# A change to a kernel

A Trainium2 kernel in raw Bass. Each change is traced through the code before it is run; then its result is given, and at the end why.

## The inputs

From the reference program:

~~~python
D_MODEL = 1024
BATCH = 1
SEQ = 512
DEPTH = 1
GRID_W = 64
CTX_LEN = 256
MIX_W = D_MODEL
NA_HEADS = 8
NA_HEAD_DIM = 64
NA_W = NA_HEADS * NA_HEAD_DIM
NA_KH = 8
NA_KW = 16
SGU_GROUPS = 8
SGU_W = MIX_W - NA_W
SGU_GROUP_DIM = SGU_W // SGU_GROUPS
SGU_CHUNK = 128
IN_COLS = 3 * NA_W + 2 * SGU_W
N_GROUPS = 4
EXPERTS_PER_GROUP = 4
N_EXPERTS = N_GROUPS * EXPERTS_PER_GROUP
TOP_K = 2
D_EXPERT = D_MODEL // 2
N_MOD = 6
EPS = 1e-6
DEPTH_2 = 2
D_MIX = D_MODEL
D_CONV = D_MIX // 4
D_LRU = D_MIX // 4
D_ATTN = D_MIX // 2
CONV_KERNEL = 31
LRU_HEADS = 4
LRU_HEAD_DIM = D_LRU // LRU_HEADS
LRU_CONV = 4
LRU_C = 8.0
HEAD_DIM = 64
N_Q_HEADS = D_ATTN // HEAD_DIM
N_KV_HEADS = 2
GQA_REP = N_Q_HEADS // N_KV_HEADS
KV_DIM = N_KV_HEADS * HEAD_DIM
WINDOW = 128
BLOCK = 128
REL_BUCKETS = 32
REL_MAX_DIST = 128
D_FF = 2816
ALPHA = (2.0 * DEPTH_2) ** 0.25
BETA = (8.0 * DEPTH_2) ** -0.25
LN_EPS = 1e-5
D_IN = 2 * D_CONV + 2 * D_LRU + D_ATTN + 2 * KV_DIM
def setup_inputs(seed=0):
    out = dict(first_inputs(seed))
    for name, value in second_inputs(seed + 1).items():
        if name != "x":
            out[name + "_2"] = value
    return out
def setup_inputs(seed=0):
    import zlib
    import numpy as np
    out = dict(_drawn_inputs(seed))
    spreads = {}
    factors = {'q_gain': 8.0,
     'k_gain': 8.0,
     'rpb': 8.0,
     'sgu_ln': 200.0,
     'sgu_b': 200.0,
     'out_gain': 16.587,
     'rg_b': 200.0,
     're_b': 200.0,
     'conv_dw_b_2': 8.0,
     'conv_ln_g_2': 3.138,
     'conv_ln_b_2': 8.0,
     'lru_conv_b_2': 3.857,
     'lru_ba_2': 64.0,
     'lru_bx_2': 31.638,
     'attn_sinks_2': 23.436,
     'rg_w': 2.889,
     're_w': 3.533,
     'w1': 2.746,
     'rel_bias_2': 2.782}
    for name, (base, spread) in spreads.items():
        noise = np.random.default_rng([zlib.crc32(name.encode()), seed]).standard_normal(out[name].shape)
        drawn = base * np.exp(spread * noise) if base else spread * noise
        out[name] = __import__('jax').numpy.asarray(drawn.astype(out[name].dtype))
    for name, factor in factors.items():
        out[name] = (out[name] * factor).astype(out[name].dtype)
    return out
~~~

## The kernel

This version passes the check below. Parts that the changes do not touch are left out, as marked.

~~~python
import concourse.bass as bass
from concourse import mybir
from contextlib import ExitStack
import numpy as np
import math
f32 = mybir.dt.float32
f32r = mybir.dt.float32r
ALU = mybir.AluOpType
ACT = mybir.ActivationFunctionType
AX = mybir.AxisListType
ds = bass.ds
P = 128
SEQ = 512
D = 1024
KC = D // P
TB = SEQ // P
HALF = 512
LAYERS = 2
D_FF = 2816
FC = D_FF // P
# ... lines 21 to 29 left out
CONV_K = 31
LRU_K = 4
LRU_C = 8.0
QH = 8
BAND = 2 * P
NEG = -1e30
REL_BUCKETS = 32
REL_MAX_DIST = 128
DIST = 3 * P
# ... lines 39 to 43 left out
GRID = 64
KW = 16
RP = 2 * GRID - 1
NDR = 15
WCOLS = 32
QCOLS = 16
# ... lines 50 to 53 left out
D_EXP = 512
# ... lines 55 to 59 left out
    def __init__(self, at, pairs=0):
        self.at, self.pairs, self.slot = at, pairs, at % 2
# ... lines 62 to 65 left out
class DistanceRows:
    def __init__(self, nc, room, sem, A, PS):
        self.nc, self.A, self.PS = nc, A, PS
        self.rows = nc.dram_tensor("dist_rows", [QH, P, DIST], f32, kind="Internal").ap()
        self.bucket_hot, self.relb = room[0:32, 0, 0:DIST], room[0:32, 0, DIST:DIST + QH]
        self.mask, self.by_dist = room[:, 0, HALF:HALF + DIST], room[:, 1, 0:DIST]
        self.wide = room[0:32, 1, HALF:HALF + P]
        self.loaded, self.widened, self.product, self.ready, self.stored = [sem("dist_" + n) for n in ("loaded", "widened", "product", "ready", "stored")]
# ... lines 74 to 94 left out
def shared(nc, ctx):
    S = Shared()
    sb = lambda n, shape, dt=f32: ctx.enter_context(nc.sbuf_tensor(n, shape, dt))
    sem = lambda n: ctx.enter_context(nc.semaphore(n))
    S.xtok = sb("xtok", [P, TB, D])
    S.xT_hi = sb("xT_hi", [P, KC, SEQ], f32r)
    S.xT_lo = sb("xT_lo", [P, KC, SEQ], f32r)
    S.raw = sb("w_raw", [P, 4, D])
    S.whi = sb("w_part_hi", [P, 2, D], f32r)
    S.wlo = sb("w_part_lo", [P, 2, D], f32r)
    S.ident = sb("identity", [P, P])
    S.PS = ctx.enter_context(nc.psum_tensor("PS", [P, 8, 512], f32))
    S.w_loaded = [sem("w_loaded0"), sem("w_loaded1")]
    S.w_hi, S.w_lo, S.w_used = sem("w_hi_ready"), sem("w_lo_ready"), sem("w_used")
    return S
def first_block(nc, ctx0, S, A, stop=None):
    xtok, xT_hi, xT_lo, raw, whi, wlo, ident, PS = S.xtok, S.xT_hi, S.xT_lo, S.raw, S.whi, S.wlo, S.ident, S.PS
# ... lines 112 to 114 left out
    def sem(n):
        own_sems.append(nc.alloc_semaphore(n))
        return own_sems[-1]
# ... lines 118 to 303 left out
        kc, of_ctx = i % KC, i // KC
# ... lines 305 to 316 left out
    def modulate_dve(dve, i):
# ... lines 318 to 324 left out
        nc.vector.tensor_tensor(lo, full, hi.bitcast(f32), ALU.subtract).then_inc(rd1, 1)
# ... lines 326 to 328 left out
    late = ((3, 0.0), (4, 1.0), (5, 0.0), (2, 0.0))
# ... lines 330 to 348 left out
    with nc.Block() as block:
# ... lines 350 to 389 left out
        def _(pe):
# ... lines 391 to 394 left out
            for n in range(N_WIN):
# ... lines 396 to 409 left out
                if kp == 0 and g >= 2:
                    pe.wait_ge(evac1, g - 1)
                    pe.wait_ge(s_out, 2 + min(g - 2, len(late)))
# ... lines 413 to 474 left out
        def _(dve):
# ... lines 476 to 536 left out
            def late_row(n):
                s = LATE_TURN[n]
                dve.wait_ge(s_wide, 2 + s + 1)
                dve.wait_ge(s_brow, 32 + 16 * len(late))
# ... lines 541 to 583 left out
    S.distance_rows = DistanceRows(nc, raw, sem, A, PS)
# ... lines 585 to 593 left out
    def value_rows(queue, b):
        for j in range(2):
            src = bass.AP(v_rows.tensor, (4 * j * GRID + W_FROM[b]) * HALF, [[GRID * HALF, 4], [HALF, WCOLS], [1, HALF]])
            queue.dma_start(v_win[b][:, j * HALF:(j + 1) * HALF], src).then_inc((s_vw, s_vp)[b // 2], 16)
# ... lines 598 to 600 left out
    with nc.Block() as block:
# ... lines 602 to 622 left out
        def _(sp):
# ... lines 624 to 631 left out
            sp.dma_start(ys[MIN_BLOCKS * P:, :].rearrange("(j p) d -> p j d", p=P),
                         vs[:, 0:2, :].rearrange("p a n -> p (a n)").unsqueeze(1).to_broadcast([P, MAX_BLOCKS - MIN_BLOCKS, D])).then_inc(s_zd, 16)
# ... lines 634 to 636 left out
        def _(pe):
            def scores(u):
# ... lines 639 to 647 left out
                for i in range(2):
                    b, bank = u % 2 * 2 + i, u % 2 * 2 + i
# ... lines 650 to 705 left out
        def _(act):
# ... lines 707 to 722 left out
            for u in range(PAIRS_):
# ... lines 724 to 728 left out
                nc.scalar.activation(pT[:, u % 2, 0, :, :].rearrange("p j q -> p (j q)"), PS[:, 4, :], ACT.Copy).then_inc(a_pt, 1)
# ... lines 730 to 732 left out
                if u == TB:
                    act.drain()
                    nc.scalar.activation(ssum[:, 0:TB], ssum[:, 0:TB], ACT.Sqrt, bias=eps6[:, 0:1], scale=1.0 / HALF).then_inc(sgr, 1)
        @block.vector
        def _(dve):
# ... lines 738 to 758 left out
            def finish(u):
                h = u // 2
                dve.wait_ge(a_o, u + 1)
                at = u % 2 * 2
                V.tensor_tensor(ona[:, at:at + 2, h * HD:(h + 1) * HD], PS[:, 6 + u % 2, 0:2 * P].rearrange("p (b d) -> p b d", d=P)[:, :, h % 2 * HD:(h % 2 + 1) * HD],
                                dn[:, u % 4, :].unsqueeze(2).to_broadcast([P, 2, HD]), ALU.mult).then_inc(a_oo, 1)
# ... lines 765 to 799 left out
    s_sr, tr5, hi5, rd5 = [sem("mrg_" + n) for n in ("root", "tr", "hi", "ready")]
# ... lines 801 to 808 left out
    with nc.Block() as block:
        @block.gpsimd
        def _(pool):
            nc.gpsimd.memset(sqb[:, 0:2, :], 0.0).then_inc(s_z2, 1)
            pool.wait_ge(s_z2, 1)
            pool.dma_start(xs_rows.rearrange("(j p) d -> p j d", p=P),
                           sqb[:, 0:2, :].rearrange("p a n -> p (a n)").unsqueeze(1).to_broadcast([P, MAX_BLOCKS + 1, D])).then_inc(s_xsz, 16)
# ... lines 816 to 825 left out
        def _(act):
            def turn(i):
# ... lines 828 to 833 left out
                nc.scalar.activation(xT_hi[:, kc, :], PS[:, 4 + i % 4, :], ACT.Copy, scale=out_gT[:, kc:kc + 1]).then_inc(hi5, 1)
# ... lines 835 to 843 left out
            nc.scalar.activation(ssum[:, 0:TB], ssum[:, 0:TB], ACT.Sqrt, bias=eps6[:, 0:1], scale=1.0 / HALF).then_inc(s_sr, 1)
# ... lines 845 to 855 left out
        def _(dve):
            V = nc.vector
            def turn(i):
# ... lines 859 to 864 left out
                V.tensor_tensor(xT_lo[:, kc, :], tmp[:, i % 2, :], xT_hi[:, kc, :].bitcast(f32), ALU.subtract).then_inc(rd5, 1)
# ... lines 866 to 937 left out
    slots = sb(moe, "slots", [P, 2, TB])
# ... lines 939 to 943 left out
    late = sb(moe, "late_constants", [P, 32])
# ... lines 945 to 958 left out
    xs_tok = sb(moe, "slot_tokens", [P, D])
    flat_hi, flat_lo = (t[:, :, :].rearrange("p k n -> p (k n)").rearrange("p (s n) -> p s n", n=D) for t in (xT_hi, xT_lo))
    def part(flat, more, s):
# ... lines 962 to 965 left out
    e_hi, e_lo, e_used, e_sc, e_xs, e_xt, e_xh, e_xl, e_sl, e_hd, e_tr, e_hh, e_hl, e_y, e_st, e_all = [
        sem("ex_" + n) for n in ("hi", "lo", "used", "rows_scattered", "rows_loaded", "rows_tr", "rows_hi", "rows_lo", "silu", "hid", "tr",
                                 "hT_hi", "hT_lo", "y", "store", "all_stored")]
    e_half, e_half_hi, e_half_lo = [sem("ex_first_half_" + n) for n in ("tr", "hi", "lo")]
# ... lines 970 to 980 left out
        near, last = [engine.value_load(plan[0:1, at:at + 1], min_val=EXPERTS - 2, max_val=MAX_BLOCKS) for at in (26, 25)]
# ... lines 982 to 984 left out
    def expert_lo(t):
        nc.vector.wait_ge(e_hi, t.done)
        nc.vector.tensor_tensor(e_wlo(t.slot), e_raw(t.slot), e_whi(t.slot).bitcast(f32), ALU.subtract).then_inc(e_lo, 1)
    def scatter(i):
        k, b = i // TB, i % TB
        nc.gpsimd.indirect_dma_start(out=xs_rows[:, :], out_offset=bass.IndirectOffsetOnAxis(ap=slot_i[:, k, b:b + 1], axis=0), in_=hf[:, b, :], in_offset=None).then_inc(e_sc, 16)
# ... lines 991 to 994 left out
    hf_hi, hf_lo = sb(rt, "h_ffn_hi", [P, TB, D], f32r), sb(rt, "h_ffn_lo", [P, TB, D], f32r)
    in_first = sb(rt, "first_slots_hot", [P, TB, P], f32r)
    rw = sb(rt, "router_w", [P, KC, 20])
    rbT = sb(rt, "router_b", [20, 1])
    lower = sb(rt, "before", [P, P])
    ones = sb(rt, "ones_rt", [P, P])
    first4 = sb(rt, "first4", [P, 4])
    jrow = sb(rt, "block_numbers", [P, P])
    lgT = sb(rt, "logitsT", [20, SEQ])
# ... lines 1004 to 1006 left out
    r1 = sb(rt, "r1", [P, 4, TB])
    r16 = sb(rt, "r16", [P, 8, TB, 16])
    unit16 = sb(rt, "ones_row", [P, 16])
    cnt = sb(rt, "counts", [P, 6, 16])
    jk = sb(rt, "slot_constants", [P, 2, 16])
    over = sb(rt, "over", [P, 16, 3])
# ... lines 1013 to 1020 stand in the diff
        sp.dma_start(rbT[0:4, :], A["rg_b"][0].unsqueeze(1)).then_inc(q_ld, 16)
        sp.dma_start(rbT[4:20, :], A["re_b"][0].rearrange("g e -> (g e)").unsqueeze(1)).then_inc(q_ld, 16)
        for n in range(FIRST - 2):
            load_up(sp, n, slice(0, 1), n)
        for n in range(RAW - FIRST):
            load_up(sp, FIRST + n, slice(1, 2), n)
        sp.wait_ge(q_n, TB)
# ... lines 1028 to 1030 left out
    def router_pool(pool):
# ... lines 1032 to 1034 left out
        pool.drain().then_inc(q_x, 1)
        pool.wait_ge(q_slots, 1)
        for i in range(5):
            scatter(i)
    def router_act(act):
        def expert_hi(n):
            t = At(0, n)
            act.wait_ge(e_ld[t.slot % RAW], t.loads)
            nc.scalar.activation(e_whi(t.slot), e_raw(t.slot), ACT.Copy).then_inc(e_hi, 1)
        for kc in range(0, KC, 2):
            act.wait_ge(q_tr, kc + 1)
            nc.scalar.activation(hfT[:, kc, :], PS[:, kc, :], ACT.Copy).then_inc(q_ev, 1)
        for b in range(TB):
            act.wait_ge(q_n, b + 1)
            nc.scalar.activation(hf_hi[:, b, :], hf[:, b, :], ACT.Copy).then_inc(q_hh, 1)
        act.wait_ge(q_lgT, 1)
        nc.scalar.activation(lgT[:, :], PS[0:20, 0, :], ACT.Identity, bias=rbT[:, 0:1]).then_inc(q_lgT_out, 1)
        for n in range(3):
            expert_hi(n)
        act.wait_ge(q_e1, 2)
        nc.scalar.activation(r1[:, 2, :], r1[:, 1, :], ACT.Exp).then_inc(q_e2, 1)
        nc.scalar.activation(r80[:, 5, 0:TB, :], r80[:, 4, 0:TB, :], ACT.Exp).then_inc(q_e2, 1)
        for n in range(3, PART):
            expert_hi(n)
        for h in range(2):
            act.wait_ge(q_in, h + 1)
            nc.scalar.activation(xs_tok[:, h * HALF:(h + 1) * HALF], PS[:, 6 + h, :], ACT.Copy).then_inc(q_xs, 1)
    def router_pe(pe):
        for b in range(TB):
            pe.wait_ge(q_n, b + 1)
            for kc in range(KC):
                last = nc.tensor.transpose(PS[:, kc, b * P:(b + 1) * P], hf[:, b, kc * P:(kc + 1) * P], ident[:, :])
                if b == TB - 1:
                    last.then_inc(q_tr, 1)
        pe.wait_ge(q_ld, 96)
        for kc in range(KC):
            pe.wait_ge(q_ev_v if kc % 2 else q_ev, kc // 2 + 1)
            last = nc.tensor.matmul(PS[0:20, 0, :], rw[:, kc, :], hfT[:, kc, :], start=kc == 0, stop=kc == KC - 1)
        last.then_inc(q_lgT, 1)
        pe.wait_ge(q_lgT_out, 1)
        for b in range(TB):
            last = nc.tensor.transpose(PS[:, 1, b * 20:(b + 1) * 20], lgT[:, b * P:(b + 1) * P], ident[0:20, 0:20])
        last.then_inc(q_lg, 1)
        pe.wait_ge(q_x, 1)
        pe.wait_ge(q_m, 1)
        masks = r16[:, 2, :, :].rearrange("p b n -> p (b n)")
        nc.tensor.matmul(PS[:, 4, 0:TB * 16], ones[:, :], masks, start=True, stop=True)
# ... lines 1082 to 1092 stand in the diff
        dr = dve.drain
        V.reciprocal(ssum[:, 0:TB], ssum[:, 0:TB])
        dr()
        def scaled(b):
            STT(hf[:, b, :], xtok[:, b, :], ssum[:, b:b + 1], scf_row, ALU.mult, ALU.mult)
        def shifted(b):
            TT(hf[:, b, :], hf[:, b, :], shf_row, ALU.add).then_inc(q_n, 1)
        scaled(0)
        for b in range(TB):
            dr()
# ... lines 1103 to 1105 left out
        for kc in range(1, KC, 2):
            dve.wait_ge(q_tr, kc + 1)
            V.tensor_copy(hfT[:, kc, :], PS[:, kc, :]).then_inc(q_ev_v, 1)
        dve.wait_ge(q_ld, 96)
        TS(jk[:, 0, :], jrow[:, 0:16], float(P), None, ALU.mult)
        TS(jk[:, 1, :], jrow[:, 0:16], -float(P), float(P * (EXPERTS - 1)), ALU.mult, ALU.add)
        TS(jmore[:, 0, :], jrow[:, 0:24], -float(EXPERTS), None, ALU.add)
        STT(jmore[:, 1, :], jrow[:, 0:24], float(EXPERTS), jrow[:, 0:24], ALU.is_lt, ALU.mult)
        for b in range(TB):
            dve.wait_ge(q_hh, b + 1)
            TT(hf_lo[:, b, :], hf[:, b, :], hf_hi[:, b, :].bitcast(f32), ALU.subtract)
        four = lambda a: a.unsqueeze(2).to_broadcast([P, SETS, 4])
        lg, hot_1, hot_2, work = [r80[:, k, :, :] for k in range(4)]
        top_1, top_2, gap, which = [top[:, k, :] for k in range(4)]
# ... lines 1120 to 1131 left out
        dve.wait_ge(q_lg, 1)
# ... lines 1133 to 1140 left out
        for k, hot in ((0, hot_1), (1, hot_2)):
# ... lines 1142 to 1145 left out
        dr().then_inc(q_m, 1)
        by_set = lambda t: t.rearrange("p (b s) -> p b s", b=TB)
        TT(r80[:, 5, 0:TB, :], by_set(gap)[:, :, 1:5], hot_g, ALU.mult)
        TT(r80[:, 4, 0:TB, :], of_group(lg)[:, :, 0:4], by_set(top_1)[:, :, 0:1].to_broadcast([P, TB, 4]), ALU.subtract).then_inc(q_e1, 1)
        dr()
        V.tensor_reduce(r1[:, 1, :], r80[:, 5, 0:TB, :], AX.X, ALU.add).then_inc(q_e1, 1)
        dve.wait_ge(q_rk, 1)
# ... lines 1153 to 1159 left out
        TT(cnt[:, 0, :], earlier[:, 3, :], of_block[:, 3, :], ALU.add)
        TT(r16[:, 5, :, :], PS[:, 5, 0:TB * 16].rearrange("p (b n) -> p b n", b=TB), earlier, ALU.add)
        dr()
        TT(over[:, :, :], cnt[:, 0, :].unsqueeze(2).to_broadcast([P, 16, 3]), jk[:, 0, 1:4].unsqueeze(1).to_broadcast([P, 16, 3]), ALU.is_gt)
        dr()
        V.tensor_reduce(cnt[:, 1, :], over[:, :, :], AX.X, ALU.add)
        TT(r16[:, 6, :, :], r16[:, 5, :, :], jk[:, 0, :].unsqueeze(1).to_broadcast([P, TB, 16]), ALU.add)
        dr()
        V.tensor_tensor_scan(cnt[:, 2, :], unit16[:, :], cnt[:, 1, :], 0.0, ALU.mult, ALU.add)
        dr()
        TT(cnt[:, 3, :], cnt[:, 2, :], cnt[:, 1, :], ALU.subtract)
        dr()
        STT(cnt[:, 4, :], cnt[:, 3, :], float(P), jk[:, 1, :], ALU.mult, ALU.add)
        dr()
        STT(r16[:, 7, :, :], r16[:, 5, :, :], float(P), cnt[:, 4, :].unsqueeze(1).to_broadcast([P, TB, 16]), ALU.is_ge, ALU.mult)
        dr()
        TT(r16[:, 6, :, :], r16[:, 6, :, :], r16[:, 7, :, :], ALU.add)
        dr()
        TT(r16[:, 0:2, :, :].rearrange("p k b n -> p k (b n)"), r16[:, 0:2, :, :].rearrange("p k b n -> p k (b n)"),
           r16[:, 6, :, :].rearrange("p b n -> p (b n)").unsqueeze(1).to_broadcast([P, 2, TB * 16]), ALU.mult)
        dr()
        V.tensor_reduce(slots[:, :, :].rearrange("p k b -> p (k b)"), r16[:, 0:2, :, :].rearrange("p k b n -> p (k b) n"), AX.X, ALU.add)
        dr()
        V.tensor_copy(slot_i[:, :, :], slots[:, :, :]).then_inc(q_slots, 1)
# ... lines 1184 to 1189 stand in the diff
        dr()
        STT(bjf[:, 0:24], bjf[:, 0:24], float(EXPERTS - 1), jmore[:, 1, :], ALU.min, ALU.add)
        for at, more in ((24, 0), (25, 1), (26, 2)):
            TS(bjf[:, at:at + 1], cnt[:, 2, 15:16], float(EXPERTS - more), None, ALU.add)
        dr()
        TS(bjf[:, 0:24], bjf[:, 0:24], float(EXPERTS - 1), None, ALU.min)
        dr()
        V.tensor_copy(plan[:, 0:27], bjf[:, 0:27]).then_inc(q_plan, 1)
        base, late_slot, pos = late[:, 0:1], late[:, 8:12], late[:, 12:16]
        TS(base, cnt[:, 2, 15:16], float(P), float(P * (EXPERTS - 1)), ALU.mult, ALU.add)
        TT(late_slot, slots[:, 0, :], slots[:, 1, :], ALU.max)
        dr()
        TT(pos, late_slot, base.to_broadcast([P, TB]), ALU.subtract)
        TT(late[:, 16:24].rearrange("p (k b) -> p k b", k=2), slots[:, :, :], base.unsqueeze(2).to_broadcast([P, 2, TB]), ALU.is_ge)
        for n in range(2):
            expert_lo(At(0, n))
        dve.wait_ge(q_e2, 2)
        V.tensor_reduce(r1[:, 1, :], r80[:, 5, 0:TB, :], AX.X, ALU.add)
        TS(r1[:, 3, :], r1[:, 2, :], 1.0, None, ALU.add)
        dr()
        TT(r1[:, 3, :], r1[:, 3, :], r1[:, 1, :], ALU.mult)
        dr()
# ... lines 1212 to 1217 stand in the diff
    ex = ExitStack()
    KE = D_EXP // P
    sb(ex, "line_pad_rows", [P, 48])
    yb = sb(ex, "y_buf", [P, D])
    xs_hi = sb(ex, "rows_T_hi", [P, KC, P], f32r)
    xs_lo = sb(ex, "rows_T_lo", [P, KC, P], f32r)
    sl = sb(ex, "silu_e", [P, D_EXP])
    hid = sb(ex, "hidden_e", [P, D_EXP])
# ... lines 1226 to 1228 left out
    in_lastT = sb(ex, "last_slots_hotT", [P, SEQ], f32r)
    XS, HT = (xs_hi, xs_lo), (hT_hi, hT_lo)
    l_hot, l_tr, l_hotT = sem("last_hot"), sem("last_hot_turned"), sem("last_hot_ready")
    def experts_sp(sp, first_tile):
        router_sp(sp)
        def rows(j):
            sp.dma_start(xs_tok[:, :], xs_rows[ds(j * P, P), :]).then_inc(e_xs, 16)
        for n in range(RAW - FIRST, FIRST):
            wait_lo(sp, At(0, n - RAW + FIRST))
            load_up(sp, FIRST + n, slice(1, 2), n)
# ... lines 1239 to 1250 stand in the diff
                wait_lo(sp, At(j, n, 1))
                load_up(sp, FIRST + n, ds(e, 1), n)
                if n == 3:
                    sp.wait_ge(e_xt, j)
                    rows(j)
# ... lines 1256 to 1259 left out
        sp.wait_ge(e_xt, n_blocks)
        rows(n_blocks)
# ... lines 1262 to 1270 left out
    def experts_pool(pool):
        router_pool(pool)
        for i in range(5, 2 * TB):
            scatter(i)
        G = nc.gpsimd
# ... lines 1276 to 1281 stand in the diff
        G.tensor_tensor(is_late, is_late, gates[:, :, :], ALU.mult)
        pool.drain()
        G.tensor_tensor(shift, shift, slots[:, :, :], ALU.add)
        G.tensor_tensor(g_last, is_late[:, 0, :], is_late[:, 1, :], ALU.add)
# ... lines 1286 to 1304 stand in the diff
            wait_lo(pe, t)
            for kk in range(2):
                kc = n % 4 * 2 + kk
                last = product(PS[:, 2 + n // 4, :], XS, (slice(None), kc), (e_whi(t.slot), e_wlo(t.slot)), (slice(None), slice(kk * D_EXP, (kk + 1) * D_EXP)), kc == 0, kc == KC - 1)
            last.then_inc(e_used, 1)
        def down(t, k):
            wait_lo(pe, t)
            for h in range(2):
                last = product(PS[:, 6 + h, :], HT, (slice(None), k), (e_whi(t.slot), e_wlo(t.slot)), (slice(None), slice(h * HALF, (h + 1) * HALF)), k == 0, k == KE - 1)
            last.then_inc(e_used, 1)
        def hidden_T(n):
            for k in range(KE):
                last = nc.tensor.transpose(PS[:, 4, k * P:(k + 1) * P], hid[:, k * P:(k + 1) * P], ident[:, :])
            last.then_inc(e_tr, 1)
        pe.wait_ge(q_plan, 1)
# ... lines 1320 to 1325 stand in the diff
            up(At(0, n))
            if n == 5:
                rows_T(2, True)
        with pe.Fori(1, n_blocks) as j:
            pe.wait_ge(e_hd, j + 1)
# ... lines 1331 to 1344 left out
        for b in range(TB):
            last = nc.tensor.transpose(PS[:, 5, b * P:(b + 1) * P], in_last[:, b, :], ident[:, :])
# ... lines 1347 to 1349 left out
        for h in range(2):
            for k in range(KE):
# ... lines 1352 to 1354 left out
                last = product(PS[:, 6 + h, :], HT, (slice(None), k), (e_whi(t.slot), e_wlo(t.slot)), (slice(None), slice(h * HALF, (h + 1) * HALF)), k == 0, k == KE - 1)
            last.then_inc(e_used, KE // 2)
    def experts_act(act):
        router_act(act)
        def send(n):
            act.wait_ge(e_y, n + 1)
            act.dma_start(ys[ds(n * P - P, P), :], yb[:, :]).then_inc(e_st, 16)
        def hi(t):
            act.wait_ge(e_ld[t.slot % RAW], t.loads)
            if not (t.first and t.n < PART):
                act.wait_ge(e_used, t.free)
            nc.scalar.activation(e_whi(t.slot), e_raw(t.slot), ACT.Copy).then_inc(e_hi, 1)
        def rows_hi(n):
            act.wait_ge(e_xt, n)
            nc.scalar.activation(xs_hi[:, :, :].rearrange("p k n -> p (k n)"), PS[:, 0:2, :].rearrange("p a n -> p (a n)"), ACT.Copy).then_inc(e_xh, 1)
        def hidden_hi(n):
            act.wait_ge(e_tr, n)
            nc.scalar.activation(hT_hi[:, :, :].rearrange("p k n -> p (k n)"), PS[:, 4, :], ACT.Copy).then_inc(e_hh, 1)
        def silu(n, t):
            act.wait_ge(e_used, t.done)
            act.wait_ge(e_hd, n)
            nc.scalar.activation(sl[:, :], PS[:, 2, :], ACT.Silu).then_inc(e_sl, 1)
        for h in range(2):
# ... lines 1378 to 1383 stand in the diff
            hi(At(0, n))
        def turn(j, first):
            hi(At(j, 0))
            hi(At(j, 1))
# ... lines 1388 to 1391 left out
            act.wait_ge(e_used, At(j, 7, 1).done)
            rows_hi(j + 1)
# ... lines 1394 to 1411 left out
        nc.scalar.activation(in_lastT[:, :], PS[:, 5, :], ACT.Copy).then_inc(l_hotT, 1)
        act.wait_ge(e_used, Near(11).done)
    def experts_dve(dve):
        router_dve(dve)
        V = nc.vector
        lo = expert_lo
        def rows_lo(n):
            dve.wait_ge(e_xh, n)
            V.tensor_tensor(xs_lo[:, :, :].rearrange("p k n -> p (k n)"), PS[:, 0:2, :].rearrange("p a n -> p (a n)"), xs_hi[:, :, :].rearrange("p k n -> p (k n)").bitcast(f32), ALU.subtract).then_inc(e_xl, 1)
        def hidden(n, t):
            dve.wait_ge(e_sl, n)
            dve.wait_ge(e_used, t.done)
            V.tensor_tensor(hid[:, :], sl[:, :], PS[:, 3, :], ALU.mult).then_inc(e_hd, 1)
        def hidden_lo(n):
            dve.wait_ge(e_hh, n)
            V.tensor_tensor(hT_lo[:, :, :].rearrange("p k n -> p (k n)"), PS[:, 4, :], hT_hi[:, :, :].rearrange("p k n -> p (k n)").bitcast(f32), ALU.subtract).then_inc(e_hl, 1)
        def rows_out(n, done):
            dve.wait_ge(e_used, done)
            dve.wait_ge(e_st, 16 * n)
            V.tensor_tensor(yb[:, :], PS[:, 6:8, :].rearrange("p a n -> p (a n)"), gf_row[:, :], ALU.mult).then_inc(e_y, 1)
        V.sem_inc(e_st, 16)
        V.sem_inc(e_y, 1)
        V.sem_inc(e_hd, 1)
        for h in range(2):
            dve.wait_ge(*((e_half_hi, 1) if h == 0 else (e_xh, 1)))
# ... lines 1437 to 1443 stand in the diff
        Near, Last, before_last = tail(dve)
        def turn(j, first):
            for n in range(5 if first else 2):
                lo(At(j, n))
# ... lines 1448 to 1461 left out
        hidden(n_blocks, Near(7))
        rows_out(before_last, Near(11).done)
        hidden_lo(n_blocks)
        lo(Last(2))
# ... lines 1466 to 1472 stand in the diff
    def finish():
        nc.clear_and_free_semaphores(own_sems)
        nc.all_engine_barrier()
    S.finish_first = finish
# ... lines 1477 to 1483 left out
CUT = SEQ // 2
# ... lines 1485 to 1492 left out
def second_block(nc, ctx, S, A, out):
    xtok, xT_hi, xT_lo, ident, PS = S.xtok, S.xT_hi, S.xT_lo, S.ident, S.PS
    whi, wlo = S.whi, S.wlo
    def sem(n):
        return ctx.enter_context(nc.semaphore(n))
    def sb(c, n, shape, dt=f32):
        return c.enter_context(nc.sbuf_tensor(n, shape, dt))
    flat = lambda t: t.rearrange("p a n -> p (a n)")
# ... lines 1501 to 1507 left out
    def split_hi(t):
# ... lines 1509 to 1511 left out
        nc.scalar.activation(t.hi, raw[t.n % 4], ACT.Copy).then_inc(w_hi, 1)
    def split_lo(t):
        nc.vector.wait_ge(w_hi, t.made)
        nc.vector.tensor_tensor(t.lo, raw[t.n % 4], t.hi.bitcast(f32), ALU.subtract).then_inc(w_lo, 1)
# ... lines 1516 to 1532 left out
    def ffn_tile(s, k, h=None, tail=None, turns=0):
# ... lines 1534 to 1536 left out
        if k < 2 * UP_HEAD:
            at = FC - 12 + 2 * (k - 2)
# ... lines 1539 to 1597 left out
    def sums(b, h):
        at = xtok[:, b, h * HALF:(h + 1) * HALF]
# ... lines 1600 to 1615 left out
    def ln_finish_dve(dve, s, half, rows_done=None):
        at = slice(2 * half, 2 * half + 2)
# ... lines 1618 to 1631 left out
    def transposes(pe, s, half):
        if s:
            pe.wait_ge(ln_done, 2 * (s - 1) + half + 1)
        else:
            pe.wait_ge(rows_in, 2 * half + 2)
        for kc in (0, 4, 1, 5, 2, 6, 3, 7):
# ... lines 1638 to 1640 left out
    def turn_act(act, s, half, kc):
# ... lines 1642 to 1646 left out
        nc.scalar.activation(xT_hi[:, kc, cols], src, ACT.Copy).then_inc(xT_hi_ready, 1)
    def turn_dve(dve, s, half, kc):
# ... lines 1649 to 1651 left out
        nc.vector.tensor_tensor(xT_lo[:, kc, cols], src, xT_hi[:, kc, cols].bitcast(f32), ALU.subtract).then_inc(xT_ready, 1)
# ... lines 1653 to 1655 left out
    rows_in, consts_set = sem("rows_added"), sem("constants_set")
# ... lines 1657 to 1665 left out
    def ffn(s):
# ... lines 1667 to 1669 left out
        with ExitStack() as c:
# ... lines 1671 to 1695 left out
            with nc.Block() as block:
# ... lines 1697 to 1707 left out
                def _(sp):
# ... lines 1709 to 1721 left out
                    if final:
                        rows = out[0].rearrange("(b p) d -> p b d", p=P)
                        for b in range(TB):
                            sp.wait_ge(rows_final, b + 1)
                            sp.dma_start(rows[:, b, :], xtok[:, b, :]).then_inc(stored, 16)
                        sp.wait_ge(stored, 16 * TB)
                @block.scalar
                def _(act):
                    def unit(w):
# ... lines 1731 to 1735 left out
                        nc.scalar.activation(h_hi[:, ds(w.i, 1), w.cols], hsum[:, w.two:w.two + 1, 0:w.width], ACT.Copy).then_inc(f["h_hi_ready"], 1)
                    if s == 0:
# ... lines 1738 to 1740 left out
                        for h in range(2):
                            act.wait_ge(last_y, h + 1)
                            nc.scalar.activation(y_hi[h], S.last_rows[h][:, :], ACT.Copy).then_inc(last_y_hi, 1)
# ... lines 1744 to 1783 left out
                def _(dve):
                    V = nc.vector
                    def unit(w):
                        dve.wait_ge(f["silu_done"], w.done)
                        dve.wait_ge(w_used, w.up)
                        V.scalar_tensor_tensor(hsum[:, w.two, 0:w.width], silu[:, w.two, 0:w.width], 0.5, PS[:, 2 * w.two + 1, 0:w.width], ALU.mult, ALU.mult).then_inc(f["sum_done"], 1)
                        dve.wait_ge(f["h_hi_ready"], w.done)
                        V.tensor_tensor(h_lo[:, ds(w.i, 1), w.cols], hsum[:, w.two:w.two + 1, 0:w.width], h_hi[:, ds(w.i, 1), w.cols].bitcast(f32), ALU.subtract).then_inc(f["h_ready"], 1)
                    def added(b):
# ... lines 1793 to 1803 stand in the diff
                    def last_rows_lo(h):
                        dve.wait_ge(last_y_hi, h + 1)
                        V.tensor_tensor(y_lo[h], S.last_rows[h][:, :], y_hi[h].bitcast(f32), ALU.subtract).then_inc(last_y_ready, 1)
                    if s == 0:
                        ring_done, half_done = S.experts_dve(dve)
                        last_rows(0)
                        dve.wait_ge(S.e_used, ring_done)
# ... lines 1811 to 1829 stand in the diff
                        split_lo(T(2))
                        split_lo(T(3))
                        ln_finish_dve(dve, s - 1, 1)
                    unit(Unit(0))
# ... lines 1834 to 1876 left out
                def _(pe):
# ... lines 1878 to 1889 left out
                    if s == 0:
# ... lines 1891 to 1897 left out
                        pe.wait_ge(S.in_lastT_ready, 1)
# ... lines 1899 to 1945 left out
    def mixer(s):
# ... lines 1947 to 1950 left out
        with ExitStack() as c:
# ... lines 1952 to 1999 left out
            with nc.Block() as block:
# ... lines 2001 to 2026 left out
                def _(pe):
                    def unit(u):
# ... lines 2029 to 2032 left out
                        if u >= 4:
                            pe.wait_ge(m["evac"], E + u - 3)
# ... lines 2035 to 2046 left out
                    pe.wait_ge(m["evac"], E + 15)
# ... lines 2048 to 2070 left out
                def _(act):
                    def evacuate(u):
# ... lines 2073 to 2093 left out
                        op.then_inc(m["evac"], 1)
# ... lines 2095 to 2113 left out
                    for u in range(12, N_MIN + 6):
# ... lines 2115 to 2124 left out
                        if u == 17:
                            act.wait_ge(m["v_turned"], l + 1)
                            nc.scalar.activation(vt[:, :, :].rearrange("p b n -> p (b n)"), PS[:, 4, :], ACT.Copy).then_inc(m["vt_out"], 1)
# ... lines 2128 to 2144 left out
                def _(dve):
# ... lines 2146 to 2158 left out
                    def gated(half):
                        at = slice(half * CUT, (half + 1) * CUT)
                        rows = glu[:, :, CONV_K - 1 + at.start:CONV_K - 1 + at.stop]
                        dve.wait_ge(m["evac"], E + 6 * half + 4)
                        V.tensor_tensor(rows, rows, sig[:, :, at], ALU.mult)
                        dve.drain()
                    def tap(k, half=None):
                        at = slice(0, SEQ) if half is None else slice(half * CUT, (half + 1) * CUT)
                        for ch in range(2):
                            rows = glu[:, ch, at.start + k:at.stop + k]
# ... lines 2169 to 2173 left out
                    def qk_lo(n):
                        w = Unit(n + 7)
                        dve.wait_ge(m["evac"], E + w.u + 1)
# ... lines 2177 to 2208 left out
                    for k in range(EARLY_TAPS, CONV_K - PE_TAPS):
# ... lines 2210 to 2224 left out
                        if 12 <= k < 12 + LRU_K:
                            tap_l = k - 12
                            if tap_l == 0:
                                dve.wait_ge(m["evac"], E + 12)
# ... lines 2229 to 2243 left out
            with nc.Block() as block:
# ... lines 2245 to 2252 left out
                def _(pe):
                    def scores(u):
                        p, at = u % 2, 2 * (u % 2)
                        if u >= 2:
                            pe.wait_ge(m["scores_read"], U + u - 1)
                        for b in range(TB):
                            k0 = P if b == 0 else 0
                            out, rows, keys = PS[:, at + b // 2, b % 2 * BAND + k0:(b % 2 + 1) * BAND], slice(b * P, (b + 1) * P), slice(b * P - P + k0, (b + 1) * P)
# ... lines 2261 to 2303 left out
                def _(act):
                    for u in range(QH + 1):
# ... lines 2306 to 2314 left out
                        if u >= 1:
# ... lines 2316 to 2318 left out
                            nc.scalar.activation(pT[:, (u - 1) % 2, 1, :, :], PS[:, 5, :].rearrange("k (b q) -> k b q", q=P), ACT.Copy).then_inc(m["pt_out1"], 1)
# ... lines 2320 to 2325 left out
                        if u == 5:
                            act.wait_ge(m["scan_out"], l + 1)
                            nc.scalar.activation(xT_hi[:, 2:4, :], xc[:, :, :], ACT.Copy).then_inc(m["y_hi"], 1)
# ... lines 2329 to 2331 left out
                def _(dve):
# ... lines 2333 to 2354 left out
                    def normalised(u):
                        dve.wait_ge(m["o_done"], U + u + 1)
                        h = u // 2 + 4 * (u % 2)
                        V.tensor_tensor(o_tok[:, :, h * HD:(h + 1) * HD], PS[:, 6 + u % 2, :].rearrange("q (b d) -> q b d", d=P)[:, :, u % 2 * HD:(u % 2 + 1) * HD],
                                        dsum[:, u % 4, :].unsqueeze(2).to_broadcast([P, TB, HD]), ALU.mult).then_inc(m["o_out"], 1)
# ... lines 2360 to 2396 left out
            with nc.Block() as block:
# ... lines 2398 to 2403 left out
                def _(act):
                    for kc in range(4):
                        act.wait_ge(m["otr_done"], l * 4 + kc + 1)
                        nc.scalar.activation(xT_hi[:, 4 + kc, :], PS[:, kc, :], ACT.Copy).then_inc(m["y_hi"], 1)
# ... lines 2408 to 2412 left out
                    nc.scalar.activation(xT_hi[:, 0:2, :], sq[:, :, :], ACT.Copy).then_inc(m["silu_out"], 1)
# ... lines 2414 to 2422 left out
                def _(dve):
                    for kc in range(4):
                        dve.wait_ge(m["y_hi"], l * 5 + kc + 2)
                        nc.vector.tensor_tensor(xT_lo[:, 4 + kc, :], PS[:, kc, :], xT_hi[:, 4 + kc, :].bitcast(f32), ALU.subtract).then_inc(m["y_ready"], 1)
# ... lines 2427 to 2433 left out
                    nc.vector.tensor_tensor(xT_lo[:, 0:2, :], sq[:, :, :], xT_hi[:, 0:2, :].bitcast(f32), ALU.subtract).then_inc(m["conv_ready"], 1)
# ... lines 2435 to 2493 left out
def constants():
    i = np.arange(P)
    at = np.arange(3 * P)
# ... lines 2497 to 2512 left out
def laid_out(inputs):
# ... lines 2514 to 2522 left out
    rows = np.full((8, NDR, RP + 1), NEG, np.float32)
    rows[:, :, GRID - KW:GRID + KW - 1] = g("rpb")[0]
    qr, qc, kr, kc = np.ogrid[0:NB_ROWS, 0:QCOLS, 0:NB_ROWS, 0:WCOLS]
    def window(b):
        start = np.clip(QCOLS * b + qc - KW // 2, 0, GRID - KW)
        col = W_FROM[b] + kc
        at = np.where((col >= start) & (col < start + KW), GRID - 1 + col - QCOLS * b - qc, RP)
# ... lines 2530 to 2540 left out
    rows = [g("conv_dw_w_2")] + [g(n)[:, None] for n in ("conv_dw_b_2", "conv_ln_g_2", "conv_ln_b_2")] + [g("lru_conv_w_2")] + [
# ... lines 2542 to 2545 left out
def build(nc, A, out):
    with ExitStack() as ctx:
        S = shared(nc, ctx)
# ... lines 2549 to 2561 left out
~~~

## The check

Each version is built for the chip and then run in the instruction-level simulator with its race detector on. The run must end, and the outputs must be finite and agree with the reference within bounds. A version can fail by a data race, a semaphore race, a deadlock, NaN or inf, wrong values, a read of memory that it has not written, or a refusal by the build. The simulator fills memory that was never written with NaN and refuses most reads of bytes that still belong to an earlier tile.

## Change 1, to the kernel above

~~~diff
--- before.py
+++ after.py
@@ -1013,8 +1013,8 @@
     jmore = sb(rt, "block_constants", [P, 2, 24])
     bj = sb(rt, "by_block", [P, 24, 16])
     bjf = sb(rt, "by_block_sum", [P, 32])
-    q_ld, q_n, q_tr, q_ev, q_ev_v, q_lgT, q_lgT_out, q_lg, q_e1, q_e2, q_m, q_rk, q_x, q_hh, q_slots, q_in, q_xs, q_plan, q_gates = [sem("rt_" + n) for n in (
-        "loaded", "norm", "tr", "evac", "evac_v", "logitsT", "logitsT_out", "logits", "exp_in", "exp_out", "mask", "rank", "ones_set", "rows_hi", "slots", "first_hot", "first_rows", "plan_set", "gates_set")]
+    q_ld, q_n, q_tr, q_ev, q_ev_v, q_lgT, q_lgT_out, q_lg, q_e1, q_e2, q_m, q_rk, q_x, q_hh, q_slots, q_in, q_xs, q_plan, q_gates, q_in2, q_xs2 = [sem("rt_" + n) for n in (
+        "loaded", "norm", "tr", "evac", "evac_v", "logitsT", "logitsT_out", "logits", "exp_in", "exp_out", "mask", "rank", "ones_set", "rows_hi", "slots", "first_hot", "first_rows", "plan_set", "gates_set", "second_hot", "second_rows")]
     def router_sp(sp):
         for d, n in ((rw[:, :, :], "router_w"), (lower[:, :], "before"), (first4[:, :], "first4"), (jrow[:, :], "jrow")):
             sp.dma_start(d, A[n]).then_inc(q_ld, 16)
@@ -1082,11 +1082,13 @@
         nc.tensor.matmul(PS[:, 5, 0:TB * 16], lower[:, :], masks, start=True, stop=True).then_inc(q_rk, 1)
         pe.wait_ge(q_hh, TB)
         pe.wait_ge(q_slots, 2)
-        for h in range(2):
+        def chosen(hot, bank, h):
             for b in range(TB):
                 for part in (hf_hi, hf_lo):
-                    last = nc.tensor.matmul(PS[:, 6 + h, :], in_first[:, b, :], part[:, b, h * HALF:(h + 1) * HALF], start=b == 0 and part is hf_hi, stop=b == TB - 1 and part is hf_lo)
-            last.then_inc(q_in, 1)
+                    last = nc.tensor.matmul(PS[:, bank + h, :], hot[:, b, :], part[:, b, h * HALF:(h + 1) * HALF], start=b == 0 and part is hf_hi, stop=b == TB - 1 and part is hf_lo)
+            return last
+        for h in range(2):
+            chosen(in_first, 6, h).then_inc(q_in, 1)
     def router_dve(dve):
         V = nc.vector
         TT, TS, STT = V.tensor_tensor, V.tensor_scalar, V.scalar_tensor_tensor
@@ -1184,6 +1186,15 @@
         TT(r1[:, 0, :], slots[:, 0, :], slots[:, 1, :], ALU.min)
         dr()
         TT(in_first[:, :, :], jrow[:, :].unsqueeze(1).to_broadcast([P, TB, P]), r1[:, 0, :].unsqueeze(2).to_broadcast([P, TB, P]), ALU.is_equal).then_inc(q_slots, 1)
+        v = late[:, 24:28]
+        TT(v, slots[:, 0, :], slots[:, 1, :], ALU.max)
+        TS(late[:, 28:32], r1[:, 0, :], float(P), None, ALU.is_lt)
+        dr()
+        TT(v, v, r1[:, 0, :], ALU.subtract)
+        dr()
+        TT(v, v, late[:, 28:32], ALU.mult)
+        dr()
+        STT(v, v, -float(P), r1[:, 0, :], ALU.add, ALU.add)
         TT(bj[:, :, :], cnt[:, 2, :].unsqueeze(1).to_broadcast([P, 24, 16]), jmore[:, 0, :].unsqueeze(2).to_broadcast([P, 24, 16]), ALU.is_le)
         dr()
         V.tensor_reduce(bjf[:, 0:24], bj[:, :, :], AX.X, ALU.add)
@@ -1212,6 +1223,8 @@
         V.reciprocal(gates[:, 0, :], r1[:, 3, :])
         dr()
         TT(gates[:, 1, :], gates[:, 0, :], r1[:, 2, :], ALU.mult).then_inc(q_gates, 1)
+        dve.wait_ge(q_in, 2)
+        TT(in_first[:, :, :], jrow[:, :].unsqueeze(1).to_broadcast([P, TB, P]), late[:, 24:28].unsqueeze(2).to_broadcast([P, TB, P]), ALU.is_equal).then_inc(q_in2, 1)
         expert_lo(At(0, 2))
         dve.wait_ge(gf_loaded, 16)
     rt.close()
@@ -1239,12 +1252,10 @@
         sp.wait_ge(q_plan, 1)
         n_blocks = sp.value_load(plan[0:1, 24:25], min_val=EXPERTS, max_val=MAX_BLOCKS)
         Near, Last, before_last = tail(sp)
-        sp.wait_ge(e_xt, 1)
-        sp.wait_ge(e_sc, 16 * 2 * TB)
-        rows(1)
         for k in range(4):
             wait_lo(sp, At(0, k + 4))
             load_down(sp, FIRST + 8 + k, slice(0, 1), k)
+        sp.wait_ge(e_sc, 16 * 2 * TB)
         with sp.Fori(2, n_blocks) as j:
             e = sp.value_load(plan[0:1, ds(j, 1)], min_val=0, max_val=EXPERTS - 1)
             for n in range(8):
@@ -1276,6 +1287,7 @@
         g_last = late[:, 4:8]
         is_late, shift = (late[:, at:at + 8].rearrange("p (k b) -> p k b", k=2) for at in (16, 24))
         pool.wait_ge(q_gates, 1)
+        pool.wait_ge(q_in2, 1)
         G.tensor_tensor(shift, r1[:, 0, :].unsqueeze(1).to_broadcast([P, 2, TB]), slots[:, :, :], ALU.subtract)
         pool.drain()
         G.tensor_tensor(shift, shift, is_late, ALU.mult)
@@ -1286,19 +1298,22 @@
         G.tensor_tensor(gates[:, :, :], gates[:, :, :], is_late, ALU.subtract)
         pool.drain()
         G.tensor_copy(late_slot_i[:, 0:2 * TB], late[:, 24:32])
-        pool.drain()
+        pool.drain().then_inc(q_gates, 1)
         pool.wait_ge(e_all, 1)
     def experts_pe(pe):
         router_pe(pe)
         def rows_T(n, more):
-            if more:
-                pe.wait_ge(e_xs, 16 * n - 16)
+            rows = yb if isinstance(n, int) and n == 2 else xs_tok
+            if rows is yb:
+                pe.wait_ge(q_xs2, 2)
+            elif more:
+                pe.wait_ge(e_xs, 16 * n - 32)
             for kc in range(KC):
                 if kc == KC // 2 and not more:
                     last.then_inc(e_half, 1)
                 if kc % (KC // 2) == 0 and not more:
                     pe.wait_ge(q_xs, 2 * kc // KC + 1)
-                last = nc.tensor.transpose(PS[:, kc // 4, (kc % 4) * P:(kc % 4 + 1) * P], xs_tok[:, kc // 2 * 2 * P:(kc // 2 + 1) * 2 * P].rearrange("t (p k) -> t k p", k=2)[:, kc % 2, :], ident[:, :])
+                last = nc.tensor.transpose(PS[:, kc // 4, (kc % 4) * P:(kc % 4 + 1) * P], rows[:, kc // 2 * 2 * P:(kc // 2 + 1) * 2 * P].rearrange("t (p k) -> t k p", k=2)[:, kc % 2, :], ident[:, :])
             last.then_inc(e_xt, 1)
         def up(t):
             n = t.n
@@ -1320,6 +1335,12 @@
         n_blocks = pe.value_load(plan[0:1, 24:25], min_val=EXPERTS, max_val=MAX_BLOCKS)
         Near, Last, before_last = tail(pe)
         rows_T(1, False)
+        pe.wait_ge(q_in2, 1)
+        for h in range(2):
+            for b in range(TB):
+                for part in (hf_hi, hf_lo):
+                    last = nc.tensor.matmul(PS[:, 4 + h, :], in_first[:, b, :], part[:, b, h * HALF:(h + 1) * HALF], start=b == 0 and part is hf_hi, stop=b == TB - 1 and part is hf_lo)
+            last.then_inc(q_in2, 1)
         for n in range(FIRST):
             if n in (0, 2):
                 pe.wait_ge(*((e_half_lo, 1) if n == 0 else (e_xl, 1)))
@@ -1378,6 +1399,9 @@
             act.wait_ge(*((e_half, 1) if h == 0 else (e_xt, 1)))
             nc.scalar.activation(xs_hi[:, 4 * h:4 * h + 4, :].rearrange("p k n -> p (k n)"), PS[:, h, :], ACT.Copy).then_inc(e_xh if h else e_half_hi, 1)
         act.wait_ge(q_plan, 1)
+        for h in range(2):
+            act.wait_ge(q_in2, h + 2)
+            nc.scalar.activation(yb[:, h * HALF:(h + 1) * HALF], PS[:, 4 + h, :], ACT.Copy).then_inc(q_xs2, 1)
         n_blocks = act.value_load(plan[0:1, 24:25], min_val=EXPERTS, max_val=MAX_BLOCKS)
         Near, Last, before_last = tail(act)
         for n in range(PART, FIRST):
@@ -1437,7 +1461,7 @@
             V.tensor_tensor(xs_lo[:, 4 * h:4 * h + 4, :].rearrange("p k n -> p (k n)"), PS[:, h, :], xs_hi[:, 4 * h:4 * h + 4, :].rearrange("p k n -> p (k n)").bitcast(f32), ALU.subtract).then_inc(e_xl if h else e_half_lo, 1)
         for n in range(3, FIRST):
             lo(At(0, n))
-        dve.wait_ge(q_in, 2)
+        dve.wait_ge(q_in2, 3)
         V.tensor_tensor(in_last[:, :, :], jrow[:, :].unsqueeze(1).to_broadcast([P, TB, P]), late[:, 12:16].unsqueeze(2).to_broadcast([P, TB, P]), ALU.is_equal).then_inc(l_hot, 1)
         dve.wait_ge(q_plan, 1)
         n_blocks = dve.value_load(plan[0:1, 24:25], min_val=EXPERTS, max_val=MAX_BLOCKS)
@@ -1466,7 +1490,7 @@
         lo(Last(3))
         return Near(11).done, [Last(2 * h + 1).done for h in range(2)]
     S.ys, S.slot_i, S.gates, S.g_last, S.gf_row = ys, late_slot_i, gates, late[:, 4:8], gf_row
-    S.e_used, S.in_lastT, S.in_lastT_ready, S.last_rows = e_used, in_lastT, l_hotT, (sl, hid)
+    S.e_used, S.in_lastT, S.in_lastT_ready, S.last_rows, S.gates_set = e_used, in_lastT, l_hotT, (sl, hid), q_gates
     S.experts_sp, S.experts_pool, S.experts_pe, S.experts_act, S.experts_dve = experts_sp, experts_pool, experts_pe, experts_act, experts_dve
     for memory in (ex, moe, ctx):
         memory.close()
@@ -1793,11 +1817,16 @@
                         dve.wait_ge(y_in[b], 32)
                         for k in range(2):
                             last = V.scalar_tensor_tensor(xtok[:, b, :], y_rows[2 * b + k], S.gates[:, k, b:b + 1], xtok[:, b, :], ALU.mult, ALU.add)
-                            dve.drain()
+                            if k and b < 2:
+                                last.then_inc(rows_in, 1)
+                            else:
+                                dve.drain()
                     def added_last(b):
                         dve.wait_ge(last_added, b + 1)
                         at = (2 * b) % 8
-                        V.scalar_tensor_tensor(xtok[:, b, :], flat(PS[:, at:at + 2, :]), S.g_last[:, b:b + 1], xtok[:, b, :], ALU.mult, ALU.add).then_inc(rows_in, 1)
+                        last = V.scalar_tensor_tensor(xtok[:, b, :], flat(PS[:, at:at + 2, :]), S.g_last[:, b:b + 1], xtok[:, b, :], ALU.mult, ALU.add)
+                        if b >= 2:
+                            last.then_inc(rows_in, 1)
                     def last_rows(h):
                         dve.wait_ge(S.e_used, half_done[h])
                         V.tensor_tensor(S.last_rows[h][:, :], PS[:, 6 + h, :], S.gf_row[:, h * HALF:(h + 1) * HALF], ALU.mult).then_inc(last_y, 1)
@@ -1811,19 +1840,21 @@
                         split_lo(T(0))
                         last_rows_lo(0)
                         last_rows(1)
-                        added(0)
                         last_rows_lo(1)
-                        added(1)
+                        dve.wait_ge(S.gates_set, 2)
                         added_last(0)
                         added_last(1)
+                        dve.drain()
+                        added(0)
+                        added(1)
                         split_lo(T(1))
                         for kc in range(KC):
                             turn_dve(dve, 0, 0, kc)
                         split_lo(T(2))
                         split_lo(T(3))
                         added(2)
+                        added_last(2)
                         added(3)
-                        added_last(2)
                         added_last(3)
                     else:
                         ln_sums_dve(dve, 1)
~~~

### Trace

1. Hunks in order.
   - Adds semaphores `q_in2`, `q_xs2`.
   - PE router: helper `chosen`, used with `in_first` and banks 6, 7.
   - DVE router: computes `v = late[:, 24:28]`, using 28:32 as a mask. After `q_in` 2 it rebuilds `in_first` and increments `q_in2`.
   - SP: drops `rows(1)`; the `e_sc` wait moves to just before the loop.
   - Pool: waits `q_in2` 1; its last drain increments `q_gates`.
   - PE experts: `rows_T(2)` reads `yb` after `q_xs2` 2, later ones wait `e_xs` at 16n-32. New matmuls of `in_first` with `hf_hi`/`hf_lo` go into banks 4, 5.
   - ACT: copies banks 4, 5 into `yb`.
   - DVE: the `in_last` wait becomes `q_in2` 3.
   - Second block: `added_last(0/1)` moves before `added(0/1)`, with a `gates_set` wait of 2. The `rows_in` increments move.

2. Is the index right? The four steps give v = (max-min)*(min<128) - 128 + min. With min 40, max 170: 42, row 42 of block 1. With min 130: 2. With min 300: 172, matching no `jrow` value up to 127. With min 40, max 500: 372, no match. A token's two slots belong to two experts, and `cnt[:, 4]` sends overflow past the first 16 blocks, so both slots cannot lie in block 1. Each dependent step has a `dr()` before it, and several more precede the read of v. The values hold.

3. Pool later writes `shift`, which is `late[:, 24:32]`. Can it overtake the DVE read? The DVE read carries `.then_inc(q_in2, 1)` and Pool waits `q_in2` 1. Closed by `pool.wait_ge(q_in2, 1)`.

4. Semaphore counts. `q_in2`: DVE makes 1. PE waits 1 and makes 2, then 3. ACT waits 2 and 3, DVE waits 3. No wait can be met by the wrong increment, since PE's increments follow DVE's. `q_gates`: DVE 1, Pool waits 1 and makes 2, DVE in the second block waits 2. `q_xs2`: ACT 1, 2; PE waits 2. All consistent.

5. Row loads. The SP loop starts at j=2: it waits `e_xt` 2, then `rows(2)` takes `e_xs` to 16. `rows_T(3)` waits 16*3-32=16. With j=7, `rows(7)` is the sixth load, 96, and `rows_T(8)` waits 96. After the loop `rows(n_blocks)` is load n_blocks-1, as `rows_T(n_blocks+1)` needs. Inside the PE loop n is a register expression, so `isinstance` selects `xs_tok`. The moved `e_sc` wait of 128 still precedes every load.

6. Deadlock? PE waits `q_in2` 1, for which DVE needs `q_in` 2, `e_hi` 2 and `q_e2` 2, all produced in the router. ACT then waits for PE matmuls that need nothing else. No cycle.

7. PSUM. Banks 4, 5 held counts and ranks. DVE reads those before `q_slots` 2, which PE has waited for. `hidden_T` writes bank 4 only after `rows_T(2)`, which waited for both copies out. Banks are clear. `in_first` is rebuilt after `q_in` 2, so its old readers are finished.

8. Second block. DVE runs `added_last(0)`, `added_last(1)`, drain, then `added`, with a drain between its k=0 and k=1. `rows_in` reaches 2 after both rows are final, and PE's half 0 waits 2. For b=2, 3 `added` drains before `added_last`, and `rows_in` reaches 4. The moved order holds; `gates_set` 2 covers Pool's write of `gates` and `g_last`.

9. Do the operands of the new matmuls still exist? `hf_hi` and `hf_lo` are `sb(rt, ...)`. After the router, `rt.close()` runs and `ex` takes the freed space: pad 48*4=192 B, `yb` 4096, `xs_hi` 4096, `xs_lo` 4096, then `sl`, `hid` and others. In the old program the last read of the hf parts was the `q_in` group. ACT copied its banks into `xs_tok` (`q_xs`), and only after that did anything write `xs_hi`. The new matmuls stand after `rows_T(1, False)`, so that order no longer covers the hf reads.

10. The bytes, with `hf_hi` at the start of rt, as the printed list has it: `hf_hi` 0..16383, `hf_lo` 16384..32767. `yb` is 192..4287, `xs_hi` 4288..8383, `xs_lo` 8384..12479. So `xs_hi` lies on `hf_hi` blocks 1 and 2, and `xs_lo` on blocks 2 and 3. Lines 991 to 994 are left out; a buffer of 12 KiB or more there would move `hf_hi` clear of these three. The printed lines do not show one. `jrow` and `r1`, still read after `rt.close()`, lie beyond the first 32 KiB, which fits the large hf parts being the space that `ex` overlays.

11. Schedule. ACT waits `e_half` 1 (first four transposes) and writes `xs_hi[:, 0:4, :]`, then waits `e_xt` 1 and writes the rest. DVE follows with `xs_lo`. PE, right after `rows_T(1, False)`, waits only `q_in2` 1, then reads `hf_hi[:, 1, ...]`. Nothing orders ACT's `xs_hi` write against those reads, in either direction.

12. `yb` has a second overlap. ACT writes `yb[:, 0:512]` (bytes 192..2239) at `q_in2` 2, while PE's h=1 group still reads `hf_hi[:, 0, 512:]` (bytes 2048..4095). Bytes 2048..2239 are shared, unordered. The `in_last` write waits for 3, so that one is covered.

13. Weighing. Index, counts, row loads, banks and the second-block order hold. The riskiest access is the late read of `hf_hi`/`hf_lo` after their space passes to `ex`: under the printed layout it races with `xs_hi`, `xs_lo` and `yb` on every run, and wrong block 1 rows would follow. The omitted allocation lines leave doubt about the layout. Forecast: a data race on SBUF is met first.

Verdict before the run: it fails with a data race (chance of passing: 42 in 100).

### Result

The version passed the check. It also gave the right result on a Trainium2 chip.

## Why change 1 passed

A near version failed with a data race:

~~~text
RaceCondition: Single-core race (core 0)
READ(late_constants) without proper synchronization with prior op WRITE(late_constants) which is Pool instruction #66, but this READ is only synchronized with Pool instructions through #52.
Prior Instruction I-3175 :  PL TensorTensor out=[dt.float32@late_constants_set+4:[[32, 128], [1, 4]]] in=[dt.float32@late_constants_set+16:[[32, 128], [1, 4]], dt.float32@late_constants_set+20:[[32, 128], [1, 4]]] op=AluOpType.add 
[cut]
~~~

From that version to this one:

~~~diff
--- before.py
+++ after.py
@@ -1299,5 +1299,5 @@
         pool.drain()
         G.tensor_copy(late_slot_i[:, 0:2 * TB], late[:, 24:32])
-        pool.drain()
+        pool.drain().then_inc(q_gates, 1)
         pool.wait_ge(e_all, 1)
     def experts_pe(pe):
@@ -1491,5 +1491,5 @@
         return Near(11).done, [Last(2 * h + 1).done for h in range(2)]
     S.ys, S.slot_i, S.gates, S.g_last, S.gf_row = ys, late_slot_i, gates, late[:, 4:8], gf_row
-    S.e_used, S.in_lastT, S.in_lastT_ready, S.last_rows = e_used, in_lastT, l_hotT, (sl, hid)
+    S.e_used, S.in_lastT, S.in_lastT_ready, S.last_rows, S.gates_set = e_used, in_lastT, l_hotT, (sl, hid), q_gates
     S.experts_sp, S.experts_pool, S.experts_pe, S.experts_act, S.experts_dve = experts_sp, experts_pool, experts_pe, experts_act, experts_dve
     for memory in (ex, moe, ctx):
@@ -1842,4 +1842,5 @@
                         last_rows(1)
                         last_rows_lo(1)
+                        dve.wait_ge(S.gates_set, 2)
                         added_last(0)
                         added_last(1)
~~~

The easiest place to break is the moved `added_last(0)`. It reads `S.g_last`, which is `late[:, 4:8]`, written by Pool in `G.tensor_tensor(g_last, is_late[:, 0, :], is_late[:, 1, :], ALU.add)`. Before the change `added(0)` came first, behind `dve.wait_ge(y_in[b], 32)`. Its row loads likely follow Pool's later work, but those lines are left out.

`dve.wait_ge(S.gates_set, 2)` now carries the order. DVE makes `q_gates` 1. Pool waits for 1, and its drain after the copy to `late_slot_i` makes 2, so the value 2 comes after the writes of `g_last` and `gates`.

The near version lacks that increment, the export and the wait. Its message names the Pool add with output at +4 and inputs at +16 and +20, and a read of `late_constants` that is ordered only through Pool instruction #52, while the write is #66. The reader is not named; it is likely `added_last(0)`. The deciding rule comes from the message and the code: a cross-engine read needs a wait that covers the producing write.

The Trainium skill's page "PSUM — Partial Sum Buffer" says that an increment on a drain signals an idle engine, which is how Pool's increment is placed here.

The trace in hindsight. Step 10 went wrong: "`hf_hi` at the start of rt" was assumed, then steps 11 to 13 treated the overlap as a race "on every run". It set the escape condition itself, a buffer of 12 KiB or more, and said that none was shown. That threshold is also slightly wrong: `xs_lo` ends at byte 12479, so 12 KiB (12288 bytes) would still leave 192 bytes of overlap, and 12480 bytes are needed. The printed code points to one: `hfT[:, kc, :]` receives `PS[:, kc, :]` for eight kc, which is 8 * 512 * 4 = 16384 bytes, and no printed allocation makes it.

If it comes first in `rt`, then pad, `yb`, `xs_hi` and `xs_lo` end at byte 12480, clear of the hf parts. `hid` would end at 16576, touching 192 bytes of `hf_hi`, but it is written only after up products that follow the new matmuls on PE. This layout is likely, not shown. The clean race check contradicts the claimed certainty.

Step 8 named the `gates_set` wait correctly, but in one clause; it never asked what ordered the old read. The other recounts (index, `e_xs`, `q_in2`) stand.

To carry over. When a read is moved ahead of another engine's results, find the wait that the old position supplied and check that the new one covers the producing write. Before claiming that a longer-lived buffer is overwritten, place every buffer the code uses, including those whose allocations are not printed.
